# A change to a kernel

A Trainium2 kernel in Tile for eight cores. Each change is traced through the code before it is run; then its result is given, and at the end why.

## The reference

~~~python
import jax, jax.numpy as jnp
from jax import lax
import numpy as np
D_MODEL = 1024
BATCH = 1
SEQ = 1024
DEPTH = 1
CHUNK = 64
N_META = 16
D_MIX = D_MODEL
D_ATTN = D_MIX // 2
HEAD_DIM = 64
N_HEADS = D_ATTN // HEAD_DIM
D_POOL = D_MIX - D_ATTN
POOL_WINDOWS = (2, 4, 8, 16)
N_POOL_GROUPS = len(POOL_WINDOWS)
POOL_GROUP_DIM = D_POOL // N_POOL_GROUPS
D_IN = 3 * D_ATTN + N_HEADS + D_POOL
D_FF = ((8 * D_MODEL + 3 * 256 - 1) // (3 * 256)) * 256
Q_BLOCK = 128
EPS = 1e-6
kernel_name = "hymba_fox_poolformer_block"
def _rmsnorm(x, w):
    x32 = x.astype(jnp.float32)
    y = x32 * lax.rsqrt(jnp.mean(x32 * x32, axis=-1, keepdims=True) + EPS)
    return (y * w.astype(jnp.float32)).astype(x.dtype)
def _forgetting_attention(q, k, v, cum_logf):
    L = q.shape[2]
    scale = HEAD_DIM ** -0.5
    outs = []
    for q0 in range(0, L, Q_BLOCK):
        q1 = min(q0 + Q_BLOCK, L)
        qb = q[:, :, q0:q1]
        kp = k[:, :, :q1]
        vp = v[:, :, :q1]
        s = jnp.einsum("bhqd,bhkd->bhqk", qb, kp).astype(jnp.float32) * scale
        s = s + (cum_logf[:, :, q0:q1, None] - cum_logf[:, :, None, :q1])
        t_idx = jnp.arange(q0, q1)[:, None]
        s_idx = jnp.arange(q1)[None, :]
        s = jnp.where(s_idx <= t_idx, s, -jnp.inf)
        p = jax.nn.softmax(s, axis=-1).astype(v.dtype)
        outs.append(jnp.einsum("bhqk,bhkd->bhqd", p, vp))
    return jnp.concatenate(outs, axis=2)
def _trailing_mean_minus_self(u, window):
    L = u.shape[1]
    cs = jnp.concatenate([jnp.zeros_like(u[:, :1]), jnp.cumsum(u, axis=1)], axis=1)
    t = jnp.arange(L)
    lo = jnp.maximum(t + 1 - window, 0)
    total = cs[:, 1:] - cs[:, lo]
    count = (t + 1 - lo).astype(jnp.float32)[None, :, None]
    return total / count - u
def _layer(h, norm1_w, w_in, b_fgate, q_norm_w, k_norm_w, w_pool, pool_scale,
           w_out, norm2_w, w_gate, w_up, w_down):
    B, L, _ = h.shape
    n1 = _rmsnorm(h, norm1_w)
    proj = n1 @ w_in.astype(h.dtype)
    q, k, v, fg, u = jnp.split(
        proj, [D_ATTN, 2 * D_ATTN, 3 * D_ATTN, 3 * D_ATTN + N_HEADS], axis=-1)
    q = _rmsnorm(q.reshape(B, L, N_HEADS, HEAD_DIM), q_norm_w).transpose(0, 2, 1, 3)
    k = _rmsnorm(k.reshape(B, L, N_HEADS, HEAD_DIM), k_norm_w).transpose(0, 2, 1, 3)
    v = v.reshape(B, L, N_HEADS, HEAD_DIM).transpose(0, 2, 1, 3)
    log_f = jax.nn.log_sigmoid((fg + b_fgate.astype(fg.dtype)).astype(jnp.float32))
    cum_logf = jnp.cumsum(log_f.transpose(0, 2, 1), axis=-1)
    a_out = _forgetting_attention(q, k, v, cum_logf)
    a_out = a_out.transpose(0, 2, 1, 3).reshape(B, L, D_ATTN)
    u32 = u.astype(jnp.float32)
    pooled = jnp.stack(
        [_trailing_mean_minus_self(u32[..., g * POOL_GROUP_DIM:(g + 1) * POOL_GROUP_DIM], w)
         for g, w in enumerate(POOL_WINDOWS)], axis=2).astype(h.dtype)
    p_out = jnp.einsum("blgc,gcd->blgd", pooled, w_pool.astype(h.dtype)).reshape(B, L, D_POOL)
    p_out = p_out * pool_scale.astype(h.dtype)
    mix = jnp.concatenate([a_out, p_out], axis=-1) @ w_out.astype(h.dtype)
    h = h + mix
    n2 = _rmsnorm(h, norm2_w)
    ffn = (jax.nn.silu(n2 @ w_gate.astype(h.dtype)) * (n2 @ w_up.astype(h.dtype))) @ w_down.astype(h.dtype)
    return h + ffn
def setup_float32(seed: int = 0) -> dict:
    key = jax.random.key(0)
    ks = jax.random.split(key, 16)
    x = jax.random.normal(ks[0], (BATCH, SEQ, D_MODEL), jnp.float32)
    meta_tokens = jax.random.normal(ks[1], (N_META, D_MODEL), jnp.float32)
    norm1_w = 1.0 + 0.05 * jax.random.normal(ks[2], (DEPTH, D_MODEL), jnp.float32)
    w_in = jax.random.normal(ks[3], (DEPTH, D_MODEL, D_IN), jnp.float32) * D_MODEL ** -0.5
    w_in = w_in.at[:, :, 3 * D_ATTN:3 * D_ATTN + N_HEADS].multiply(0.1)
    b_fgate = 2.0 + 2.0 * jax.random.uniform(ks[4], (DEPTH, N_HEADS), jnp.float32)
    q_norm_w = 1.0 + 0.05 * jax.random.normal(ks[5], (DEPTH, HEAD_DIM), jnp.float32)
    k_norm_w = 1.0 + 0.05 * jax.random.normal(ks[6], (DEPTH, HEAD_DIM), jnp.float32)
    w_pool = jax.random.normal(ks[7], (DEPTH, N_POOL_GROUPS, POOL_GROUP_DIM, POOL_GROUP_DIM),
                               jnp.float32) * POOL_GROUP_DIM ** -0.5
    pool_scale = 1.0 + 0.1 * jax.random.normal(ks[8], (DEPTH, D_POOL), jnp.float32)
    w_out = jax.random.normal(ks[9], (DEPTH, D_MIX, D_MODEL), jnp.float32) * D_MIX ** -0.5
    norm2_w = 1.0 + 0.05 * jax.random.normal(ks[10], (DEPTH, D_MODEL), jnp.float32)
    w_gate = jax.random.normal(ks[11], (DEPTH, D_MODEL, D_FF), jnp.float32) * D_MODEL ** -0.5
    w_up = jax.random.normal(ks[12], (DEPTH, D_MODEL, D_FF), jnp.float32) * D_MODEL ** -0.5
    w_down = jax.random.normal(ks[13], (DEPTH, D_FF, D_MODEL), jnp.float32) * D_FF ** -0.5
    return {"x": x, "meta_tokens": meta_tokens, "norm1_w": norm1_w, "w_in": w_in,
            "b_fgate": b_fgate, "q_norm_w": q_norm_w, "k_norm_w": k_norm_w,
            "w_pool": w_pool, "pool_scale": pool_scale, "w_out": w_out,
            "norm2_w": norm2_w, "w_gate": w_gate, "w_up": w_up, "w_down": w_down}
def reference_float32(x, meta_tokens, norm1_w, w_in, b_fgate, q_norm_w, k_norm_w, w_pool,
              pool_scale, w_out, norm2_w, w_gate, w_up, w_down):
    B = x.shape[0]
    meta = jnp.broadcast_to(meta_tokens.astype(x.dtype)[None], (B, N_META, D_MODEL))
    h = jnp.concatenate([meta, x], axis=1)
    for layer in range(DEPTH):
        h = _layer(h, norm1_w[layer], w_in[layer], b_fgate[layer], q_norm_w[layer],
                   k_norm_w[layer], w_pool[layer], pool_scale[layer], w_out[layer],
                   norm2_w[layer], w_gate[layer], w_up[layer], w_down[layer])
    return h[:, N_META:]
_drawn_inputs = setup_float32
def setup_float32(seed=0):
    import zlib
    import numpy as np
    out = dict(_drawn_inputs(seed))
    spreads = {}
    factors = {'q_norm_w': 6.835, 'k_norm_w': 6.639}
    for name, (base, spread) in spreads.items():
        noise = np.random.default_rng([zlib.crc32(name.encode()), seed]).standard_normal(out[name].shape)
        drawn = base * np.exp(spread * noise) if base else spread * noise
        out[name] = __import__('jax').numpy.asarray(drawn.astype(out[name].dtype))
    for name, factor in factors.items():
        out[name] = (out[name] * factor).astype(out[name].dtype)
    return out
def setup_inputs():
    return {k: jnp.asarray(v).astype(jnp.bfloat16) for k, v in setup_float32(0).items()}
def reference(**inputs):
    out = reference_float32(**{k: v.astype(jnp.float32) for k, v in inputs.items()})
    return jax.tree.map(lambda v: v.astype(jnp.bfloat16), out)
~~~

## The kernel

This version passes the check below.

~~~python
import numpy as np
import ml_dtypes
from concourse import bass, mybir
from concourse.libnrt import PhysicalAddress, get_dma_mask_from_physical, logical_to_physical_core_id
BF = mybir.dt.bfloat16
F32 = mybir.dt.float32
AF = mybir.ActivationFunctionType
ALU = mybir.AluOpType
AX = mybir.AxisListType.X
EPS = 1e-6
NEG = -1e30
WINDOWS = (2, 4, 8, 16)
NHOLD = 15
def input_shard_spec():
    every = ("core_a", "core_b", "hbm")
    return {"x": (None, every, None), "b_fgate": (None, every), "w_gate": (None, None, "hbm"),
            "w_up": (None, None, "hbm"), "w_down": (None, "hbm", None)}
def _tables():
    ident = np.eye(128, dtype=np.float32)
    k = np.arange(128)[:, None]
    t = np.arange(128)[None, :]
    mask_q = np.where(t > k, NEG, 0.0)
    mask_k = np.where(k > t, NEG, 0.0)
    cst = np.concatenate([ident, mask_q, mask_k], 1).astype(ml_dtypes.bfloat16)
    bands = []
    for r in range(8):
        w = WINDOWS[r // 2]
        a0 = np.where((k <= t) & (k > t - w), 1.0 / w, 0.0) - ident
        a1 = np.where(k - 128 > t - w, 1.0 / w, 0.0)
        bands.append(np.concatenate([a0, a1], 1))
    band = np.stack(bands).astype(ml_dtypes.bfloat16)
    tri = np.where(k <= t, 0.0, -1.0)
    f = np.concatenate([tri, np.ones((128, 128))], 1).astype(np.float32)
    return cst, band, f
def kernel(tc, ins, outs):
    nc = tc.nc
    out = outs[0]
    x = ins["x"][0]
    meta = ins["meta_tokens"]
    w_in = ins["w_in"][0]
    w_pool = ins["w_pool"][0]
    w_out = ins["w_out"][0]
    w_gate = ins["w_gate"][0]
    w_up = ins["w_up"][0]
    w_down = ins["w_down"][0]
    DFF = w_gate.shape[1]
    NF = DFF // 128
    cst_np, band_np, f_np = _tables()
    t_cst = nc.inline_tensor(cst_np)
    t_band = nc.inline_tensor(band_np)
    t_f = nc.inline_tensor(f_np)
    SYNC = mybir.DependencyInfo(mybir.DependencyClass.Sync, mybir.DependencyReason.DATA)
    with tc.sbuf_pool(name="cst", bufs=1) as cp, \
            tc.sbuf_pool(name="wts", bufs=1) as wp, \
            tc.sbuf_pool(name="work", bufs=2) as sp, \
            tc.psum_pool(name="ps", bufs=2) as pp:
        def T(shape, dt, name):
            return cp.tile(shape, dt, name=name)
        def PS(shape, dt, tag):
            return pp.tile(shape, dt, name="ps" + tag, tag=tag, bufs={"A": 5, "S": 3}[tag])
        rP = T([64, 8, 128], BF, "rP")
        rT = T([128, 4, 128], BF, "rT")
        hxo = T([128, 1024], BF, "hxo")
        hxp = T([128, 1024], BF, "hxp")
        rso = T([128, 1], F32, "rso")
        rsp = T([128, 1], F32, "rsp")
        cst = T([128, 384], BF, "cst")
        band = T([128, 256], BF, "band")
        ftab = T([128, 256], F32, "ftab")
        ident = cst[:, 0:128]
        eps = T([128, 1], F32, "eps")
        one = T([128, 1], F32, "one")
        xo = T([128, 1024], BF, "xo")
        xm = T([16, 1024], BF, "xm")
        w1 = T([128, 8, 257], BF, "w1")
        prn = T([1, 1024], BF, "prn")
        onr = T([1, 128], BF, "onr")
        n2r = T([128, 1024], BF, "n2r")
        prm = T([6, 128], BF, "prm")
        prb = T([128, 6], BF, "prb")
        prf = T([128, 6], F32, "prf")
        bfv = T([128, 1], BF, "bfv")
        bfl = T([128, 1], F32, "bfl")
        wk = T([128, 1], F32, "wk")
        wpl = T([64, 8, 128], BF, "wpl")
        qk = T([128, 9, 2, 128], BF, "qk")
        vu = T([128, 9, 3, 64], BF, "vu")
        mp = [T([128, 128], BF, f"mp{j}") for j in range(3)]
        zm = T([128, 9], F32, "zm")
        lf = T([128, 9], F32, "lf")
        incl = T([128, 9], F32, "incl")
        zero9 = T([128, 9], F32, "zero9")
        kT = T([128, 9, 128], BF, "kT")
        qT = T([128, 8, 128], BF, "qT")
        aT = T([64, 8, 128], BF, "aT")
        poT = T([64, 8, 128], BF, "poT")
        r0 = T([16, 1], F32, "r0")
        rown = T([128, 1], F32, "rown")
        woP = wp.tile([128, 4, 1024], BF, name="woP")
        woA = wp.tile([128, 4, 1024], BF, name="woA")
        ep_cm = tc.sbuf_pool(name="early", bufs=1)
        ep = ep_cm.__enter__()
        xTa = [ep.tile([128, 8, 512], BF, name=f"xTa{h}") for h in range(2)]
        cc_cm = tc.collective(replica_groups=[list(range(8))],
                              shared_outs=[e[:] for e in xTa] + [rP[:], rT[:], hxp[:], rsp[:]], sems=5)
        with cc_cm as cc, tc.manual_schedule():
            nc.scalar.preload_act_table_set("natural_log_exp_and_others")
            def loadw(eng, pid, n, c0):
                return eng.dma_start(out=w1[:, :, n * 64:n * 64 + 64],
                                     in_=w_in[:, bass.ds(pid * 64 + c0, 64)].rearrange("(k p) n -> p k n", p=128))
            nc.sync.dma_start(out=xo[:], in_=x[:, :])
            nc.gpsimd.dma_start(out=cst[:], in_=t_cst[:, :])
            nc.scalar.dma_start(out=prn[:], in_=ins["norm1_w"][0:1, :])
            nc.gpsimd.dma_start(out=xm[:], in_=meta[:, :])
            nc.vector.memset(prm[:], 0.0)
            nc.vector.memset(onr[:], 1.0)
            pid_s = nc.sync.partition_id()
            for n, c0 in enumerate((0, 512, 1024, 1544)):
                loadw(nc.sync, pid_s, n, c0)
            nc.sync.dma_start(out=w1[:, :, 256:257],
                              in_=w_in[:, bass.ds(pid_s + 1536, 1)].rearrange("(k p) n -> p k n", p=128))
            nc.gpsimd.dma_start(out=bfv[:], in_=ins["b_fgate"][0:1, 0:1].to_broadcast([128, 1]))
            nc.gpsimd.dma_start(out=prm[0:4, :], in_=ins["pool_scale"][0].rearrange("(k p) -> k p", p=128))
            nc.gpsimd.dma_start(out=prm[4:5, 0:64], in_=ins["q_norm_w"][0:1, :])
            nc.gpsimd.dma_start(out=prm[5:6, 0:64], in_=ins["k_norm_w"][0:1, :])
            xT0 = ep.tile([128, 8, 128], BF, name="xT0")
            nc.vector.memset(xT0[:], 0.0)
            nc.vector.memset(eps[:], EPS)
            nc.vector.memset(one[:], 1.0)
            nc.vector.memset(zero9[:], 0.0)
            nc.vector.memset(wk[:], 1.0)
            nc.vector.memset(qk[:], 0.0)
            nc.vector.memset(qk[:, :, 0, 64:66], 1.0)
            nc.vector.memset(qk[:, :, 1, 96:97], -1.0)
            nc.vector.memset(qk[:, :, 0, 67:68], 1.0)
            nc.vector.memset(qk[0:112, 0, 1, 67:68], NEG)
            nc.vector.memset(vu[:, :, 1, :], 1.0)
            for m_ in mp:
                nc.vector.memset(m_[:], 0.0)
            bulk = []
            def load(dst, src):
                d = nc.sync.dma_start(out=dst, in_=src)
                prev = bulk[-3] if len(bulk) >= 3 else xsend
                tc.add_manual_dep(d.ins, prev.ins.name, SYNC, reason="pace")
                bulk.append(d)
                return d
            FC = [(c, min(512, DFF - c)) for c in range(0, DFF, 512)]
            wgu = [wp.tile([128, 2, 8, n], BF, name=f"wgu{c}") for c, n in FC]
            wdn = wp.tile([128, NF, 1024], BF, name="wdn")
            todo = []
            for h in range(2):
                s = slice(2 * h, 2 * h + 2)
                todo.append((woP[:, s, :], w_out[512 + 256 * h:768 + 256 * h].rearrange("(g d) n -> d g n", d=128)))
            wA = w_out[0:512].rearrange("(p a) n -> p a n", a=4)
            for h in range(2):
                todo.append((woA[:, :, h * 512:h * 512 + 512], wA[:, :, h * 512:h * 512 + 512]))
            wd = w_down.rearrange("(f p) n -> p f n", p=128)
            for (c, n), wt in zip(FC, wgu):
                for h, w in ((0, w_gate), (1, w_up)):
                    for kk in (0, 4):
                        todo.append((wt[:, h, kk:kk + 4, 0:n],
                                     w[kk * 128:kk * 128 + 512, c:c + n].rearrange("(k p) n -> p k n", p=128)))
            for f in range(0, NF, 3):
                todo.append((wdn[:, f:min(f + 3, NF), :], wd[:, f:min(f + 3, NF), :]))
            def invroot(dst, ss, n):
                lnx = sp.tile([n, 1], F32, name="lnx", bufs=2)
                nc.scalar.activation(lnx[:], ss, AF.Ln, bias=eps[0:n, :], scale=1.0 / 1024)
                nc.scalar.activation(dst, lnx[:], AF.Exp, scale=-0.5)
            def warm(n):
                ps = PS([128, 384], F32, "A")
                for _ in range(n):
                    nc.tensor.matmul(ps[:], lhsT=ident, rhs=cst[:], start=True, stop=True)
            n1b = []
            for h in range(2):
                n1b.append(PS([128, 512], F32, "A"))
                nc.tensor.matmul(n1b[h][:], lhsT=onr[:], rhs=prn[:, h * 512:h * 512 + 512], start=True, stop=True)
            warm(3)
            ssx = sp.tile([128, 2], F32, name="ssx", bufs=1)
            jka = ep.tile([128, 512], BF, name="jka")
            jkv = ep.tile([128, 512], BF, name="jkv")
            nc.scalar.activation(jka[:], xo[:, 0:512], AF.Square, accum_out=ssx[:, 0:1])
            nc.vector.scalar_tensor_tensor(jkv[:], xo[:, 512:1024], 1.0, xo[:, 512:1024], ALU.mult, ALU.mult,
                                           accum_out=ssx[:, 1:2])
            sst = sp.tile([128, 1], F32, name="sst", bufs=1)
            nc.vector.tensor_tensor(sst[:], ssx[:, 0:1], ssx[:, 1:2], ALU.add)
            invroot(rown[:], sst[:], 128)
            jkm = ep.tile([16, 1024], BF, name="jkm")
            ssm = sp.tile([16, 1], F32, name="ssm", bufs=1)
            nc.scalar.activation(jkm[:], xm[:], AF.Square, accum_out=ssm[:])
            xn = ep.tile([128, 1024], BF, name="xn")
            xTo = ep.tile([128, 8, 128], BF, name="xTo")
            for h in range(2):
                c = slice(h * 512, h * 512 + 512)
                nc.vector.scalar_tensor_tensor(xn[:, c], xo[:, c], rown[:, 0:1], n1b[h][:], ALU.mult, ALU.mult)
            for h in range(2):
                pt = PS([128, 4, 128], BF, "S")
                for k in range(4):
                    nc.tensor.transpose(pt[:, k, :], xn[:, (4 * h + k) * 128:(4 * h + k + 1) * 128], ident)
                xsend = (nc.vector.tensor_copy if h else nc.scalar.copy)(xTo[:, 4 * h:4 * h + 4, :], pt[:])
                inc = cc.remote_dma_broadcast_einops(xTa[h][:], xTo[:, 4 * h:4 * h + 4, :].rearrange("p k t -> p (k t)"),
                                                     remote_sem=cc.sems[h], repeat="R p f -> S p R f")
            for h in range(2):
                cc.wait_inc(cc.sems[h], inc, acquire=[xTa[h][:]])
            invroot(r0[:], ssm[:], 16)
            warm(5)
            xmn = ep.tile([16, 1024], BF, name="xmn")
            for h in range(2):
                c = slice(h * 512, h * 512 + 512)
                nc.vector.scalar_tensor_tensor(xmn[:, c], xm[:, c], r0[:, 0:1], n1b[h][0:16, :], ALU.mult, ALU.mult)
            pt = PS([128, 8, 16], BF, "S")
            for k in range(8):
                nc.tensor.transpose(pt[:, k, :], xmn[:, k * 128:(k + 1) * 128], ident[0:16, 0:16])
            nc.vector.tensor_copy(xT0[:, :, 112:128], pt[:])
            nc.gpsimd.dma_start(out=ftab[:], in_=t_f[:, :])
            pid_g = nc.gpsimd.partition_id()
            nc.gpsimd.dma_start(out=band[:], in_=t_band[bass.ds(pid_g, 1), :, :].rearrange("o p f -> p (o f)"))
            nc.gpsimd.dma_start(out=n2r[:], in_=ins["norm2_w"][0:1, :].to_broadcast([128, 1024]))
            nc.gpsimd.dma_start(out=wpl[:], in_=w_pool.rearrange("g (h c) d -> c (g h) d", c=64))
            def params():
                pr = PS([128, 6], BF, "S")
                nc.tensor.transpose(pr[:], prm[:], ident[0:6, 0:6])
                nc.vector.tensor_copy(prb[:], pr[:])
                nc.vector.tensor_copy(prf[:], pr[:])
                nc.vector.scalar_tensor_tensor(wk[0:64, :], prf[0:64, 4:5], 0.125, prf[0:64, 5:6], ALU.mult, ALU.mult)
            pps = {}
            pf = ep.tile([128, 9, 257], F32, name="pf")
            def half(b, h):
                if h == 0:
                    pps[b] = PS([128, 257], F32, "A")
                for k in range(4):
                    lhsT = xT0[:, 4 * h + k, :] if b == 0 else xTa[h][:, b - 1, k * 128:k * 128 + 128]
                    nc.tensor.matmul(pps[b][:], lhsT=lhsT, rhs=w1[:, 4 * h + k, :],
                                     start=(h == 0 and k == 0), stop=(h == 1 and k == 3))
            def project(b):
                half(b, 1)
                nc.scalar.copy(pf[:, b, :], pps[b][:])
                nc.gpsimd.tensor_copy(vu[:, b, 0:3:2, :], pf[:, b, 128:256].rearrange("p (a c) -> p a c", a=2))
            npair = {}
            def norm1(b0, b1):
                n = b1 - b0
                pqk = pf[:, b0:b1, 0:128].rearrange("p b (a c) -> p b a c", a=2)
                sq = ep.tile([128, n, 2, 64], F32, name="sq", tag="sq", bufs=2)
                nc.vector.tensor_tensor(sq[:], pqk, pqk, ALU.mult)
                ss = sp.tile([128, n, 2], F32, name="ssqk", tag="ssqk", bufs=3)
                nc.vector.reduce_sum(ss[:], sq[:], AX)
                npair[b0] = ss
            def norm2(b0, b1):
                n = b1 - b0
                ln = sp.tile([128, n, 2], F32, name="lnqk", tag="lnqk", bufs=3)
                nc.scalar.activation(ln[:], npair[b0][:], AF.Ln, bias=eps[:], scale=1.0 / 64)
                rs = sp.tile([128, n, 2], F32, name="rsqk", tag="rsqk", bufs=3)
                nc.scalar.activation(rs[:], ln[:], AF.Exp, scale=-0.5)
                npair[b0] = rs
            def norm3(b0, b1):
                n = b1 - b0
                pqk = pf[:, b0:b1, 0:128].rearrange("p b (a c) -> p b a c", a=2)
                (nc.gpsimd if b0 >= 5 else nc.vector).tensor_tensor(qk[:, b0:b1, :, 0:64], pqk,
                                        npair[b0][:].unsqueeze(3).to_broadcast([128, n, 2, 64]), ALU.mult)
            def gate0(b0, b1):
                n = b1 - b0
                s = slice(b0, b1)
                fg = pf[:, s, 256:257].rearrange("p b o -> p (b o)")
                az = sp.tile([128, n], F32, name="az", bufs=1)
                nc.scalar.activation(az[:], fg, AF.Abs, bias=bfl[:, 0:1])
                e = sp.tile([128, n], F32, name="e", bufs=1)
                nc.scalar.activation(e[:], az[:], AF.Exp, scale=-1.0)
                l1 = sp.tile([128, n], F32, name="l1", tag="l1", bufs=2)
                nc.scalar.activation(l1[:], e[:], AF.Ln, bias=one[:])
                nc.vector.tensor_scalar(zm[:, s], fg, bfl[:, 0:1], 0.0, ALU.add, ALU.min)
                npair["l", b0] = l1
            def gate1(b0, b1):
                s = slice(b0, b1)
                nc.vector.tensor_tensor(lf[:, s], zm[:, s], npair["l", b0][:], ALU.subtract)
                nc.vector.tensor_tensor_scan(incl[:, s], lf[:, s], zero9[:, s],
                                             0.0 if b0 == 0 else incl[:, b0 - 1:b0], ALU.add, ALU.add)
            def gate2(b0, b1):
                s = slice(b0, b1)
                pc = PS([128, b1 - b0], F32, "S")
                nc.tensor.matmul(pc[:], lhsT=ftab[:, 0:128], rhs=lf[:, s], start=True, stop=False)
                nc.tensor.matmul(pc[:], lhsT=ftab[:, 128:256], rhs=incl[:, s], start=False, stop=True)
                hi = qk[:, s, 1, 64:65].rearrange("p b o -> p (b o)")
                lo = qk[:, s, 1, 65:66].rearrange("p b o -> p (b o)")
                nc.vector.tensor_scalar(hi, pc[:], -1.0, None, ALU.mult)
                nc.vector.scalar_tensor_tensor(lo, pc[:], -1.0, hi, ALU.mult, ALU.subtract)
            def flipk(b0, b1):
                pk = PS([128, b1 - b0, 128], BF, "S")
                for j in range(b1 - b0):
                    nc.tensor.transpose(pk[:, j, :], qk[:, b0 + j, 1, :], ident)
                nc.vector.tensor_scalar(kT[:, b0:b1, :], pk[:], wk[:, 0:1], None, ALU.mult)
            def flipq(q0, q1):
                pq = PS([128, q1 - q0, 128], BF, "S")
                for j in range(q1 - q0):
                    nc.tensor.transpose(pq[:, j, :], qk[:, q0 + j + 1, 0, :], ident)
                nc.scalar.copy(qT[:, q0:q1, :], pq[:])
            kTf = kT[:].rearrange("p b t -> p (b t)")
            def rowmax(i):
                end = 128 * (i + 2)
                diag = 128 * (i + 1)
                cuts = list(range(112, end, 512)) + [end]
                m = mp[2 if i == 3 else i % 2]
                mxp = sp.tile([128, 4], F32, name="mxp", bufs=2)
                for j in range(len(cuts) - 1):
                    a, e = cuts[j], cuts[j + 1]
                    s = PS([128, 512], F32, "A")
                    d0 = max(a, diag)
                    nc.tensor.matmul(s[:, 0:e - a], lhsT=qT[:, i, :], rhs=kTf[:, a:e],
                                     start=True, stop=d0 >= e)
                    if d0 < e:
                        nc.tensor.matmul(s[:, d0 - a:e - a], lhsT=ident, rhs=cst[:, 128 + d0 - diag:128 + e - diag],
                                         start=False, stop=True)
                    if len(cuts) == 2:
                        nc.vector.reduce_max(m[:, 96:97], s[:, 0:e - a], AX)
                    else:
                        nc.vector.reduce_max(mxp[:, j:j + 1], s[:, 0:e - a], AX)
                if len(cuts) > 2:
                    nc.vector.reduce_max(m[:, 96:97], mxp[:, 0:len(cuts) - 1], AX)
            def flipm(i):
                pm = PS([128, 128], BF, "S")
                nc.tensor.transpose(pm[:], mp[2 if i == 3 else i % 2][:], ident)
                nc.vector.tensor_copy(qT[96:97, i, :], pm[96:97, :])
            pTs, pvs, rcs = {}, {}, {}
            def probs(i):
                pT = sp.tile([128, 9, 128], BF, name="pT", bufs=3)
                pTs[i] = pT
                for g in range(0, i + 2, 4):
                    n = min(4, i + 2 - g)
                    s = PS([128, 4, 128], F32, "A")
                    for j in range(n):
                        d = g + j == i + 1
                        nc.tensor.matmul(s[:, j, :], lhsT=kT[:, g + j, :], rhs=qT[:, i, :],
                                         start=True, stop=not d)
                        if d:
                            nc.tensor.matmul(s[:, j, :], lhsT=ident, rhs=cst[:, 256:384],
                                             start=False, stop=True)
                    nc.scalar.activation(pT[:, g:g + n, :], s[:, 0:n, :], AF.Exp)
            def values(i):
                pT = pTs[i]
                pv = PS([128, 128], F32, "S")
                pvs[i] = pv
                for b in range(i + 2):
                    nc.tensor.matmul(pv[:], lhsT=vu[:, b, 0:2, :].rearrange("p a c -> p (a c)"), rhs=pT[:, b, :],
                                     start=(b == 0), stop=(b == i + 1))
                ls = sp.tile([64, 128], F32, name="ls", bufs=2)
                nc.scalar.activation(ls[:], pv[64:128, :], AF.Ln)
                rc = sp.tile([64, 128], F32, name="rc", bufs=2)
                nc.scalar.activation(rc[:], ls[:], AF.Exp, scale=-1.0)
                rcs[i] = rc
            def divide(i):
                return nc.vector.tensor_tensor(aT[:, i, :], pvs[i][0:64, :], rcs[i][:], ALU.mult)
            def pooled(i0):
                ps = PS([64, 4, 128], F32, "A")
                for j in range(4):
                    i = i0 + j
                    nc.tensor.matmul(ps[:, j, :], lhsT=vu[:, i + 1, 2, :], rhs=band[:, 0:128], start=True, stop=False)
                    nc.tensor.matmul(ps[:, j, :], lhsT=vu[:, i, 2, :], rhs=band[:, 128:256], start=False, stop=True)
                nc.scalar.copy(poT[:, i0:i0 + 4, :], ps[:])
            nc.gpsimd.tensor_copy(bfl[:], bfv[:])
            warm(2)
            half(0, 0)
            params()
            project(0)
            nc.vector.memset(pf[0:112, 0, 256:257], 1e4)
            warm(3)
            for b in range(1, 6):
                half(b, 0)
            norm1(0, 1)
            norm2(0, 1)
            norm3(0, 1)
            project(1)
            project(2)
            norm1(1, 3)
            project(3)
            project(4)
            norm2(1, 3)
            gate0(0, 5)
            norm1(3, 5)
            project(5)
            norm3(1, 3)
            norm2(3, 5)
            gate1(0, 5)
            half(6, 0)
            project(6)
            norm3(3, 5)
            half(7, 0)
            project(7)
            gate2(0, 5)
            half(8, 0)
            project(8)
            norm1(5, 7)
            flipk(0, 5)
            norm2(5, 7)
            flipq(0, 4)
            norm3(5, 7)
            norm1(7, 9)
            gate0(5, 9)
            norm2(7, 9)
            norm3(7, 9)
            gate1(5, 9)
            for t_ in todo[:NHOLD]:
                load(*t_)
            rowmax(0)
            gate2(5, 9)
            rowmax(1)
            flipm(0)
            flipk(5, 9)
            rowmax(2)
            flipq(4, 8)
            pooled(0)
            ep_cm.__exit__(None, None, None)
            flipm(1)
            probs(0)
            rowmax(7)
            flipm(2)
            probs(1)
            values(0)
            pooled(4)
            inc = cc.remote_dma_broadcast_einops(rP[:], poT[:].rearrange("p s t -> p (s t)"), remote_sem=cc.sems[2],
                                                 rearrange="R p (S t) -> S p R t")
            cc.wait_inc(cc.sems[2], inc, acquire=[rP[:]])
            probs(2)
            flipm(7)
            rowmax(6)
            divide(0)
            values(1)
            probs(7)
            flipm(6)
            rowmax(5)
            divide(1)
            values(2)
            probs(6)
            values(7)
            flipm(5)
            rowmax(4)
            divide(2)
            divide(7)
            probs(5)
            values(6)
            flipm(4)
            rowmax(3)
            divide(6)
            probs(4)
            values(5)
            flipm(3)
            divide(5)
            pp_ = PS([128, 4, 128], F32, "S")
            for g in range(4):
                for h in range(2):
                    nc.tensor.matmul(pp_[:, g, :], lhsT=wpl[:, 2 * g + h, :], rhs=rP[:, 2 * g + h, :],
                                     start=(h == 0), stop=(h == 1))
            pcT = T([128, 4, 128], BF, "pcT")
            nc.vector.tensor_tensor(pcT[:], pp_[:], prb[:, 0:4].unsqueeze(2).to_broadcast([128, 4, 128]), ALU.mult)
            probs(3)
            values(4)
            divide(4)
            values(3)
            last_div = divide(3)
            hp = [PS([128, 256], F32, "A") for _ in range(4)]
            for q in range(4):
                c = slice(q * 256, q * 256 + 256)
                nc.tensor.matmul(hp[q][:], lhsT=ident, rhs=xo[:, c], start=True, stop=False)
                for g in range(4):
                    nc.tensor.matmul(hp[q][:], lhsT=pcT[:, g, :], rhs=woP[:, g, c], start=False, stop=False)
            inc = cc.remote_dma_broadcast_einops(rT[:], aT[:].rearrange("p s t -> p (s t)"), remote_sem=cc.sems[3],
                                                 rearrange="R (b a) (S t) -> S (R b) a t", sizes={"a": 4})
            cc.wait_inc(cc.sems[3], inc, acquire=[rT[:]])
            for n_, t_ in enumerate(todo[NHOLD:]):
                d = load(*t_)
                if n_ == 0:
                    tc.add_manual_dep(d.ins, last_div.ins.name, SYNC, reason="after the exchange")
            lp_cm = tc.sbuf_pool(name="late", bufs=1, reuse_waits="tile")
            lp = lp_cm.__enter__()
            for q in range(4):
                for a in range(4):
                    nc.tensor.matmul(hp[q][:], lhsT=rT[:, a, :],
                                     rhs=woA[:, a, q * 256:q * 256 + 256], start=False, stop=(a == 3))
            hb = lp.tile([128, 1024], BF, name="hb")
            hs = lp.tile([128, 1024], F32, name="hs")
            hT = hxo[:].rearrange("p (k t) -> p k t", k=8)
            ss2 = lp.tile([128, 4], F32, name="ss2")
            for q in range(4):
                c = slice(q * 256, q * 256 + 256)
                nc.vector.tensor_tensor(hb[:, c], hp[q][:], n2r[:, c], ALU.mult)
                pt = PS([128, 2, 128], BF, "S")
                for k in range(2):
                    nc.tensor.transpose(pt[:, k, :], hb[:, (q * 2 + k) * 128:(q * 2 + k + 1) * 128], ident)
                nc.scalar.copy(hT[:, q * 2:q * 2 + 2, :], pt[:])
            for q in range(4):
                jk2 = lp.tile([128, 256], BF, name="jk2", bufs=1)
                nc.scalar.activation(jk2[:], hp[q][:], AF.Square, accum_out=ss2[:, q:q + 1])
            ss3 = lp.tile([128, 1], F32, name="ss3")
            nc.vector.reduce_sum(ss3[:], ss2[:], AX)
            ln2 = lp.tile([128, 1], F32, name="ln2")
            nc.scalar.activation(ln2[:], ss3[:], AF.Ln, bias=eps[:], scale=1.0 / 1024)
            last_exp = nc.scalar.activation(rso[:], ln2[:], AF.Exp, scale=-0.5)
            silu_set = nc.scalar.preload_act_table_set("silu_and_others")
            tc.add_manual_dep(silu_set.ins, last_exp.ins.name, SYNC, reason="set change")
            for arm in tc.SwitchCoreId([mybir.EngineType.Pool], n=512):
                rank = arm.logical % 8
                phys = logical_to_physical_core_id(arm.logical - rank + (rank ^ 1), arm.node_id_4, trn_type="TRN2")
                pa = PhysicalAddress.from_phys(phys)
                me = int(arm) % 128
                mask = get_dma_mask_from_physical(me, phys)
                for dst, src in ((hxp, hxo), (rsp, rso)):
                    cc.remote_dma(dst[:], src[:], remote_sem=cc.sems[4], pid=pa.pnc, routing_id=pa.rid,
                                  dma_engine_mask=mask)
                back = bin(get_dma_mask_from_physical(phys % 128, me)).count("1")
                cc.wait_inc(cc.sems[4], 2 * back, acquire=[hxp[:], rsp[:]])
            acT = lp.tile([128, NF, 256], BF, name="acT")
            OC = [(c, 256) for c in range(0, 1024, 256)]
            ev = [lp.tile([128, 8, n], BF, name=f"ev{c}") for c, n in OC]
            pin = [lp.tile([128, n], BF, name=f"pin{c}") for c, n in OC]
            pout = [lp.tile([128, n], BF, name=f"pout{c}") for c, n in OC]
            rsB = [lp.tile([128, 128], F32, name=f"rsB{b}") for b in range(2)]
            def spread(blk):
                dg = lp.tile([128, 128], F32, name="dg", bufs=1)
                nc.vector.tensor_scalar(dg[:], ident, (rso, rsp)[blk][:, 0:1], None, ALU.mult)
                pr = PS([128, 128], F32, "S")
                nc.tensor.matmul(pr[:], lhsT=ftab[:, 128:256], rhs=dg[:], start=True, stop=True)
                nc.scalar.copy(rsB[blk][:], pr[:])
            def gateup(f, n, blk):
                hx = (hxo, hxp)[blk]
                ps = PS([128, 2, 2, 128], F32, "A")
                for h in range(2):
                    for i in range(n):
                        c = (f + i) * 128
                        for k in range(8):
                            nc.tensor.matmul(ps[:, h, i, :], lhsT=wgu[c // 512][:, h, k, c % 512:c % 512 + 128],
                                             rhs=hx[:, k * 128:k * 128 + 128], start=(k == 0), stop=(k == 7))
                return ps
            def gated(f, n, blk, ps):
                rb = rsB[blk][:].unsqueeze(1).to_broadcast([128, n, 128])
                g = lp.tile([128, 2, 128], F32, name="g", bufs=2)
                nc.vector.tensor_tensor(g[:, 0:n, :], ps[:, 0, 0:n, :], rb, ALU.mult)
                nc.scalar.activation(g[:, 0:n, :], g[:, 0:n, :], AF.Silu)
                u = lp.tile([128, 2, 128], F32, name="u", bufs=2)
                nc.vector.tensor_tensor(u[:, 0:n, :], ps[:, 1, 0:n, :], rb, ALU.mult)
                nc.gpsimd.tensor_tensor(acT[:, f:f + n, blk * 128:blk * 128 + 128], u[:, 0:n, :], g[:, 0:n, :], ALU.mult)
            FP = [(f, min(2, NF - f)) for f in range(0, NF, 2)]
            units = [(*p, 0) for p in FP[:3]] + [(*p, 1) for p in FP] + [(*p, 0) for p in FP[3:]]
            held = []
            for n_, u_ in enumerate(units):
                held.append((*u_, gateup(*u_)))
                if n_ == 0:
                    for q in range(4):
                        nc.vector.tensor_copy(hs[:, q * 256:q * 256 + 256], hp[q][:])
                    continue
                if n_ in (1, 3):
                    spread(u_[2])
                while held:
                    gated(*held.pop(0))
                if 1 < n_ < 6:
                    nc.vector.memset(ev[n_ - 2][:], 0.0)
        with tc.collective(replica_groups=[list(range(8))],
                           shared_outs=[e[:] for e in ev] + [p[:] for p in pin], sems=8) as c2, \
                tc.manual_schedule():
            c2.wait_entry_barrier(synchronizes=[e[:] for e in ev])
            def arms():
                for arm in tc.SwitchCoreId([mybir.EngineType.Pool], n=512):
                    rank = arm.logical % 8
                    base = arm.logical - rank
                    me = int(arm) % 128
                    def to(r):
                        phys = logical_to_physical_core_id(base + r, arm.node_id_4, trn_type="TRN2")
                        pa = PhysicalAddress.from_phys(phys)
                        back = bin(get_dma_mask_from_physical(phys % 128, me)).count("1")
                        return dict(pid=pa.pnc, routing_id=pa.rid,
                                    dma_engine_mask=get_dma_mask_from_physical(me, phys)), back
                    yield rank, to
            def down(c, blk):
                c0, n = OC[c]
                po = PS([128, n], F32, "A")
                for f in range(NF):
                    nc.tensor.matmul(po[:], lhsT=acT[:, f, blk * 128:blk * 128 + 128],
                                     rhs=wdn[:, f, c0:c0 + n], start=(f == 0), stop=(f == NF - 1))
                return po
            def share(c):
                po = down(c, 1)
                nc.scalar.copy(pout[c][:], po[:])
                for rank, to in arms():
                    kw, back = to(rank ^ 1)
                    c2.remote_dma(pin[c][:], pout[c][:], remote_sem=c2.sems[4 + c], **kw)
                    c2.wait_inc(c2.sems[4 + c], back, acquire=[pin[c][:]])
            def gather(c):
                cs = slice(OC[c][0], sum(OC[c]))
                po = down(c, 0)
                nc.vector.tensor_tensor(hs[:, cs], hs[:, cs], pin[c][:], ALU.add)
                nc.vector.tensor_tensor(ev[c][:, 0, :], po[:], hs[:, cs], ALU.add)
                for rank, to in arms():
                    if rank == 0:
                        c2.wait_inc(c2.sems[c], 3 * 16 + 4 * 8, acquire=[ev[c][:]])
                    else:
                        kw, back = to(0)
                        c2.remote_dma(ev[c][:, rank], ev[c][:, 0], remote_sem=c2.sems[c], **kw)
                nc.sync.dma_start(out=out[0, :, cs].rearrange("(r p) f -> p r f", p=128), in_=ev[c][:])
            share(0)
            share(1)
            gather(0)
            share(2)
            gather(1)
            share(3)
            gather(2)
            gather(3)
            lp_cm.__exit__(None, None, None)
~~~

## The check

Each version is built for the chip and then run in the instruction-level simulator with its race detector on. The run must end, and the outputs must be finite and agree with the reference within bounds. A version can fail by a data race, a semaphore race, a deadlock, NaN or inf, wrong values, a read of memory that it has not written, or a refusal by the build. The simulator fills memory that was never written with NaN and refuses most reads of bytes that still belong to an earlier tile. Tile gives a tile its slot at its first write; tiles of one tag take their slots in the order in which the code first writes them, while other ready work may be reordered; a deadlock over slots is found when the kernel is built.

## Change 1, to the kernel above

~~~diff
--- before.py
+++ after.py
@@ -14,7 +14,7 @@
 def input_shard_spec():
     every = ("core_a", "core_b", "hbm")
     return {"x": (None, every, None), "b_fgate": (None, every), "w_gate": (None, None, "hbm"),
-            "w_up": (None, None, "hbm"), "w_down": (None, "hbm", None)}
+            "w_up": (None, None, "hbm"), "w_down": (None, None, "hbm")}
 def _tables():
     ident = np.eye(128, dtype=np.float32)
     k = np.arange(128)[:, None]
@@ -31,7 +31,10 @@
     band = np.stack(bands).astype(ml_dtypes.bfloat16)
     tri = np.where(k <= t, 0.0, -1.0)
     f = np.concatenate([tri, np.ones((128, 128))], 1).astype(np.float32)
-    return cst, band, f
+    half = np.zeros((8, 128, 2), np.float32)
+    half[0::2, :, 0] = 1.0
+    half[1::2, :, 1] = 1.0
+    return cst, band, f, half
 def kernel(tc, ins, outs):
     nc = tc.nc
     out = outs[0]
@@ -45,10 +48,11 @@
     w_down = ins["w_down"][0]
     DFF = w_gate.shape[1]
     NF = DFF // 128
-    cst_np, band_np, f_np = _tables()
+    cst_np, band_np, f_np, half_np = _tables()
     t_cst = nc.inline_tensor(cst_np)
     t_band = nc.inline_tensor(band_np)
     t_f = nc.inline_tensor(f_np)
+    t_half = nc.inline_tensor(half_np)
     SYNC = mybir.DependencyInfo(mybir.DependencyClass.Sync, mybir.DependencyReason.DATA)
     with tc.sbuf_pool(name="cst", bufs=1) as cp, \
             tc.sbuf_pool(name="wts", bufs=1) as wp, \
@@ -64,6 +68,9 @@
         hxp = T([128, 1024], BF, "hxp")
         rso = T([128, 1], F32, "rso")
         rsp = T([128, 1], F32, "rsp")
+        acp = T([128, NF, 256], BF, "acp")
+        hsp = T([128, 512], F32, "hsp")
+        sel = T([128, 2], F32, "sel")
         cst = T([128, 384], BF, "cst")
         band = T([128, 256], BF, "band")
         ftab = T([128, 256], F32, "ftab")
@@ -102,7 +109,7 @@
         ep = ep_cm.__enter__()
         xTa = [ep.tile([128, 8, 512], BF, name=f"xTa{h}") for h in range(2)]
         cc_cm = tc.collective(replica_groups=[list(range(8))],
-                              shared_outs=[e[:] for e in xTa] + [rP[:], rT[:], hxp[:], rsp[:]], sems=5)
+                              shared_outs=[e[:] for e in xTa] + [rP[:], rT[:], hxp[:], rsp[:], acp[:], hsp[:]], sems=7)
         with cc_cm as cc, tc.manual_schedule():
             nc.scalar.preload_act_table_set("natural_log_exp_and_others")
             def loadw(eng, pid, n, c0):
@@ -146,7 +153,7 @@
                 return d
             FC = [(c, min(512, DFF - c)) for c in range(0, DFF, 512)]
             wgu = [wp.tile([128, 2, 8, n], BF, name=f"wgu{c}") for c, n in FC]
-            wdn = wp.tile([128, NF, 1024], BF, name="wdn")
+            wdn = wp.tile([128, 2, NF, 512], BF, name="wdn")
             todo = []
             for h in range(2):
                 s = slice(2 * h, 2 * h + 2)
@@ -154,14 +161,17 @@
             wA = w_out[0:512].rearrange("(p a) n -> p a n", a=4)
             for h in range(2):
                 todo.append((woA[:, :, h * 512:h * 512 + 512], wA[:, :, h * 512:h * 512 + 512]))
-            wd = w_down.rearrange("(f p) n -> p f n", p=128)
             for (c, n), wt in zip(FC, wgu):
                 for h, w in ((0, w_gate), (1, w_up)):
                     for kk in (0, 4):
                         todo.append((wt[:, h, kk:kk + 4, 0:n],
                                      w[kk * 128:kk * 128 + 512, c:c + n].rearrange("(k p) n -> p k n", p=128)))
-            for f in range(0, NF, 3):
-                todo.append((wdn[:, f:min(f + 3, NF), :], wd[:, f:min(f + 3, NF), :]))
+            mine = (pid_s % 2) * (NF * 128)
+            for h, r0_ in ((0, mine), (1, NF * 128 - mine)):
+                for f in range(0, NF, 4):
+                    n = min(4, NF - f)
+                    todo.append((wdn[:, h, f:f + n, :],
+                                 w_down[bass.ds(r0_ + f * 128, n * 128), :].rearrange("(f p) n -> p f n", p=128)))
             def invroot(dst, ss, n):
                 lnx = sp.tile([n, 1], F32, name="lnx", bufs=2)
                 nc.scalar.activation(lnx[:], ss, AF.Ln, bias=eps[0:n, :], scale=1.0 / 1024)
@@ -214,6 +224,7 @@
             nc.gpsimd.dma_start(out=ftab[:], in_=t_f[:, :])
             pid_g = nc.gpsimd.partition_id()
             nc.gpsimd.dma_start(out=band[:], in_=t_band[bass.ds(pid_g, 1), :, :].rearrange("o p f -> p (o f)"))
+            nc.gpsimd.dma_start(out=sel[:], in_=t_half[bass.ds(pid_g, 1), :, :].rearrange("o p f -> p (o f)"))
             nc.gpsimd.dma_start(out=n2r[:], in_=ins["norm2_w"][0:1, :].to_broadcast([128, 1024]))
             nc.gpsimd.dma_start(out=wpl[:], in_=w_pool.rearrange("g (h c) d -> c (g h) d", c=64))
             def params():
@@ -494,22 +505,31 @@
             last_exp = nc.scalar.activation(rso[:], ln2[:], AF.Exp, scale=-0.5)
             silu_set = nc.scalar.preload_act_table_set("silu_and_others")
             tc.add_manual_dep(silu_set.ins, last_exp.ins.name, SYNC, reason="set change")
-            for arm in tc.SwitchCoreId([mybir.EngineType.Pool], n=512):
-                rank = arm.logical % 8
-                phys = logical_to_physical_core_id(arm.logical - rank + (rank ^ 1), arm.node_id_4, trn_type="TRN2")
-                pa = PhysicalAddress.from_phys(phys)
-                me = int(arm) % 128
-                mask = get_dma_mask_from_physical(me, phys)
-                for dst, src in ((hxp, hxo), (rsp, rso)):
-                    cc.remote_dma(dst[:], src[:], remote_sem=cc.sems[4], pid=pa.pnc, routing_id=pa.rid,
-                                  dma_engine_mask=mask)
-                back = bin(get_dma_mask_from_physical(phys % 128, me)).count("1")
-                cc.wait_inc(cc.sems[4], 2 * back, acquire=[hxp[:], rsp[:]])
+            def arms():
+                for arm in tc.SwitchCoreId([mybir.EngineType.Pool], n=512):
+                    rank = arm.logical % 8
+                    base = arm.logical - rank
+                    me = int(arm) % 128
+                    def to(r):
+                        phys = logical_to_physical_core_id(base + r, arm.node_id_4, trn_type="TRN2")
+                        pa = PhysicalAddress.from_phys(phys)
+                        back = bin(get_dma_mask_from_physical(phys % 128, me)).count("1")
+                        return dict(pid=pa.pnc, routing_id=pa.rid,
+                                    dma_engine_mask=get_dma_mask_from_physical(me, phys)), back
+                    yield rank, to
+            def swap(sem, pairs, total=0, acquire=()):
+                for rank, to in arms():
+                    kw, back = to(rank ^ 1)
+                    for dst, src in pairs:
+                        cc.remote_dma(dst, src, remote_sem=cc.sems[sem], **kw)
+                    if total:
+                        cc.wait_inc(cc.sems[sem], total * back, acquire=list(acquire))
+            swap(4, ((hxp[:], hxo[:]), (rsp[:], rso[:])), 2, (hxp[:], rsp[:]))
             acT = lp.tile([128, NF, 256], BF, name="acT")
             OC = [(c, 256) for c in range(0, 1024, 256)]
-            ev = [lp.tile([128, 8, n], BF, name=f"ev{c}") for c, n in OC]
-            pin = [lp.tile([128, n], BF, name=f"pin{c}") for c, n in OC]
-            pout = [lp.tile([128, n], BF, name=f"pout{c}") for c, n in OC]
+            ev = [lp.tile([128, 8, 256], BF, name=f"ev{e}") for e in range(4)]
+            hown = lp.tile([128, 512], F32, name="hown")
+            hoth = lp.tile([128, 512], F32, name="hoth")
             rsB = [lp.tile([128, 128], F32, name=f"rsB{b}") for b in range(2)]
             def spread(blk):
                 dg = lp.tile([128, 128], F32, name="dg", bufs=1)
@@ -534,9 +554,9 @@
                 nc.scalar.activation(g[:, 0:n, :], g[:, 0:n, :], AF.Silu)
                 u = lp.tile([128, 2, 128], F32, name="u", bufs=2)
                 nc.vector.tensor_tensor(u[:, 0:n, :], ps[:, 1, 0:n, :], rb, ALU.mult)
-                nc.gpsimd.tensor_tensor(acT[:, f:f + n, blk * 128:blk * 128 + 128], u[:, 0:n, :], g[:, 0:n, :], ALU.mult)
+                nc.vector.tensor_tensor(acT[:, f:f + n, blk * 128:blk * 128 + 128], u[:, 0:n, :], g[:, 0:n, :], ALU.mult)
             FP = [(f, min(2, NF - f)) for f in range(0, NF, 2)]
-            units = [(*p, 0) for p in FP[:3]] + [(*p, 1) for p in FP] + [(*p, 0) for p in FP[3:]]
+            units = [(*p, b) for b, ps_ in ((0, FP[:3]), (1, FP), (0, FP[3:])) for p in ps_]
             held = []
             for n_, u_ in enumerate(units):
                 held.append((*u_, gateup(*u_)))
@@ -548,56 +568,53 @@
                     spread(u_[2])
                 while held:
                     gated(*held.pop(0))
+                if n_ == 2:
+                    for d, a, b in ((hown, 0, 1), (hoth, 1, 0)):
+                        t = [lp.tile([128, 512], F32, name=f"t{k}", bufs=2) for k in range(2)]
+                        nc.scalar.activation(t[0][:], hs[:, 0:512], AF.Copy, scale=sel[:, a:a + 1])
+                        nc.scalar.activation(t[1][:], hs[:, 512:1024], AF.Copy, scale=sel[:, b:b + 1])
+                        nc.gpsimd.tensor_tensor(d[:], t[0][:], t[1][:], ALU.add)
+                    swap(5, ((hsp[:], hoth[:]),), 1, (hsp[:],))
                 if 1 < n_ < 6:
                     nc.vector.memset(ev[n_ - 2][:], 0.0)
-        with tc.collective(replica_groups=[list(range(8))],
-                           shared_outs=[e[:] for e in ev] + [p[:] for p in pin], sems=8) as c2, \
+                if n_ == 5:
+                    swap(6, ((acp[:, 0:6, :].rearrange("p f t -> p (f t)"), acT[:, 0:6, :].rearrange("p f t -> p (f t)")),))
+            swap(6, ((acp[:, 6:NF, :].rearrange("p f t -> p (f t)"), acT[:, 6:NF, :].rearrange("p f t -> p (f t)")),),
+                 2, (acp[:],))
+            pos = {}
+            def down(e, h):
+                blk, cq = divmod(e, 2)
+                if h == 0:
+                    pos[e] = PS([128, 256], F32, "A")
+                b = blk ^ h
+                for f in range(NF):
+                    nc.tensor.matmul(pos[e][:], lhsT=(acT, acp)[h][:, f, b * 128:b * 128 + 128],
+                                     rhs=wdn[:, h, f, cq * 256:cq * 256 + 256],
+                                     start=(h == 0 and f == 0), stop=(h == 1 and f == NF - 1))
+            for e in range(3):
+                down(e, 0)
+        with tc.collective(replica_groups=[list(range(8))], shared_outs=[e[:] for e in ev], sems=4) as c2, \
                 tc.manual_schedule():
             c2.wait_entry_barrier(synchronizes=[e[:] for e in ev])
-            def arms():
-                for arm in tc.SwitchCoreId([mybir.EngineType.Pool], n=512):
-                    rank = arm.logical % 8
-                    base = arm.logical - rank
-                    me = int(arm) % 128
-                    def to(r):
-                        phys = logical_to_physical_core_id(base + r, arm.node_id_4, trn_type="TRN2")
-                        pa = PhysicalAddress.from_phys(phys)
-                        back = bin(get_dma_mask_from_physical(phys % 128, me)).count("1")
-                        return dict(pid=pa.pnc, routing_id=pa.rid,
-                                    dma_engine_mask=get_dma_mask_from_physical(me, phys)), back
-                    yield rank, to
-            def down(c, blk):
-                c0, n = OC[c]
-                po = PS([128, n], F32, "A")
-                for f in range(NF):
-                    nc.tensor.matmul(po[:], lhsT=acT[:, f, blk * 128:blk * 128 + 128],
-                                     rhs=wdn[:, f, c0:c0 + n], start=(f == 0), stop=(f == NF - 1))
-                return po
-            def share(c):
-                po = down(c, 1)
-                nc.scalar.copy(pout[c][:], po[:])
-                for rank, to in arms():
-                    kw, back = to(rank ^ 1)
-                    c2.remote_dma(pin[c][:], pout[c][:], remote_sem=c2.sems[4 + c], **kw)
-                    c2.wait_inc(c2.sems[4 + c], back, acquire=[pin[c][:]])
-            def gather(c):
-                cs = slice(OC[c][0], sum(OC[c]))
-                po = down(c, 0)
-                nc.vector.tensor_tensor(hs[:, cs], hs[:, cs], pin[c][:], ALU.add)
-                nc.vector.tensor_tensor(ev[c][:, 0, :], po[:], hs[:, cs], ALU.add)
+            outv = out[0].rearrange("(a s p) f -> p a s f", a=4, s=2)
+            def gather(e):
+                blk, cq = divmod(e, 2)
+                down(e, 1)
+                res = (hown, hsp)[blk]
+                nc.vector.tensor_tensor(ev[e][:, 0, :], pos[e][:], res[:, cq * 256:cq * 256 + 256], ALU.add)
                 for rank, to in arms():
                     if rank == 0:
-                        c2.wait_inc(c2.sems[c], 3 * 16 + 4 * 8, acquire=[ev[c][:]])
+                        c2.wait_inc(c2.sems[e], 3 * 16 + 4 * 8, acquire=[ev[e][:]])
                     else:
                         kw, back = to(0)
-                        c2.remote_dma(ev[c][:, rank], ev[c][:, 0], remote_sem=c2.sems[c], **kw)
-                nc.sync.dma_start(out=out[0, :, cs].rearrange("(r p) f -> p r f", p=128), in_=ev[c][:])
-            share(0)
-            share(1)
+                        c2.remote_dma(ev[e][:, rank], ev[e][:, 0], remote_sem=c2.sems[e], **kw)
+                slots = ev[e][:].rearrange("p (a s) f -> p a s f", s=2)
+                for s, eng in ((0, nc.sync), (1, nc.scalar)):
+                    c0 = s * 512 + cq * 256
+                    eng.dma_start(out=outv[:, :, s ^ blk, c0:c0 + 256], in_=slots[:, :, s, :])
             gather(0)
-            share(2)
             gather(1)
-            share(3)
+            down(3, 0)
             gather(2)
             gather(3)
             lp_cm.__exit__(None, None, None)
~~~

### Trace

**Step 1. Inventory.**
- `input_shard_spec`: `w_down` is split on columns instead of rows.
- `_tables` and `t_half`: a new [8,128,2] f32 table, loaded to `sel`.
- Pool `cst`: new `acp` [128,11,256] BF, `hsp` [128,512] F32, `sel` [128,2] F32. `cc` has two more shared outs and 7 semaphores.
- `wdn`: now [128,2,NF,512], with six register-offset loads from `w_down`.
- `arms` moves into `cc`, and `swap` replaces the inline exchange on semaphore 4.
- Pool `late`: `pin` and `pout` go; `hown`, `hoth`, `t0`, `t1` come.
- `gated`: the last multiply moves from Pool to Vector.
- Unit loop: residual selection and `swap(5)` at trip 2, `swap(6)` at trip 5 and after the loop.
- `down`: two halves per PSUM tile, three tiles opened in `cc`, finished in `c2`.
- `c2`: 4 semaphores, no `share`, output by two DMAs per `gather`.

**Step 2. Weight shapes and rows.** D_FF is (8959 // 768) * 256 = 2816. `w_gate` keeps 1408 columns per core, so NF = 11. `w_down` is now [2816, 512]. `mine` is 0 on even cores and 1408 on odd ones. h=0 starts at `mine`, h=1 at `NF * 128 - mine`. For f = 0, 4, 8 the counts are 4, 4, 3; the highest end is 1408 + 1024 + 384 = 2816, in bounds. Is `pid_s % 2` the "hbm" index? `hbm` is last in `every`, and `pid` already selects the head matching `b_fgate` sharded by `every`, so it is the least significant digit. The register belongs to `nc.sync`, which issues `load`. The arithmetic `%` and `int - expr` is not shown elsewhere in the code, a small build risk.

**Step 3. Load list.** It was 4 + 12 + 4 = 20 entries and is now 4 + 12 + 6 = 22. `NHOLD` = 15 leaves seven for the later loop: the last `wgu` piece and the six `wdn` pieces. All 22 regions of `wdn` and the others are written before use, since `todo[NHOLD:]` runs to its end. `bulk[-3]` pacing only looks backwards.

**Step 4. Space.** Per partition, the new `cst` pool is about 50.6 KB, `wts` 83,968 bytes (`wdn` is 22,528 either way), and `work` about 9.3 KB. `late` has `hb` 2048, `hs` 4096, `jk2` 512, `acT` 5632, `ev` 16384, `hown`+`hoth` 4096, `t0`+`t1` 8192, `rsB` 1024, `dg` 512, `g`+`u` 4096: about 46.6 KB, more than `early`. The sum is about 190.5 KB against roughly 213,000 usable bytes (the SBUF page of the Trainium skill gives about 208 KiB). It fits with over 20 KB spare.

**Step 5. Residual halves.** Table rows 0::2 have column 0 set, so an even core has sel = (1,0), an odd core (0,1). `hown` uses (a,b) = (0,1): even gets `hs[:, 0:512]`, odd gets `hs[:, 512:1024]`. `hoth` uses (1,0): the opposite half. Is `hs` complete at trip 2? Its four copies are at `n_ == 0`. `sel` is loaded by the Pool DMA next to `band`. The zeros multiply finite data. `AF.Copy` with a [128,1] scale pointer is within what the ScalarE pages describe (scale may be a per-partition pointer; copy is filler in every set), so the Silu set stays valid. The sum is a Pool add on SBUF only, legal. `t0` and `t1` have two buffers for two trips, so no slot is even recycled.

**Step 6. swap(5).** Each core sends `hoth` to `hsp` of `rank ^ 1`. The peer's other half is this core's column half, for the peer's tokens: what `blk` 1 needs. Each side sends before it waits, and the wait is 1 * `back` on semaphore 5, met only by that single send. `hsp` has its own `cst` slot with no earlier tenant, so an early arrival overwrites nothing local. No cycle: the send needs Vector and Scalar work that precedes it in each queue.

**Step 7. Activations over swap(6).** Units by hand: n 0–2 are block 0, f = 0, 2, 4; n 3–8 are block 1, f = 0 to 10; n 9–11 are block 0, f = 6, 8, 10. Is `acT[:, 0:6, :]` complete at n = 5? Block 0 f 0–5 finished at n = 2 and block 1 f = 4 is gated at n = 5 before the swap, since `held` is emptied first. Yes. The last part 6:11 goes after n = 11, when all is written. Later writes of `acT` touch 6:11 only while 0:6 may be in flight. Semaphore 6 receives two sends and is waited once at `2 * back`, the total. The DMA page warns that an intermediate count on a shared semaphore proves nothing; here the wait is for the full sum of both, and `acp[:]` is acquired whole. `spread` still runs at n = 1 and 3 before its block is gated.

**Step 8. Vector multiply.** `u` and `g` are F32 SBUF tiles starting at partition 0, so the two-input quadrant hazard does not apply. `g` comes from Scalar's Silu and is tracked by Tile.

**Step 9. down.** For `blk` = 0, h = 0 reads `acT` block 0 (own tokens, own D_FF half) with `wdn[:, 0]`. h = 1 reads `acp` block 1: the peer's block 1 is this core's tokens, on the peer's D_FF half, with `wdn[:, 1]`, the other rows. For `blk` = 1, h = 1 reads `acp` block 0, the peer's own tokens. The contraction is whole at 22 matmuls, `start` on the first only and `stop` on the last.

**Step 10. PSUM groups kept open.** Do three open groups clear each other? Each `PS([128, 256], F32, "A")` is padded to its own bank, and the PSUM page limits `first_mm` to the one bank. Tag A has 5 slots: e = 0, 1, 2 open, then 3 opens after `gather(1)`. At most four are live even if none is released, so no wait cycle. The tiles come from the outer pool `pp`, which survives the change from `cc` to `c2`. `acT`, `acp`, `wdn`, `hown`, `hsp` outlive it too.

**Step 11. gather and output.** Rank r writes `ev[e][:, 0, :]` and sends to slot r on rank 0. Rank 0 waits `3 * 16 + 4 * 8` per semaphore; senders, masks and one send per rank are unchanged, so the count holds. Slot r = 2a + s holds columns s*512 + cq*256. Tokens are block r for `blk` 0 and r ^ 1 for `blk` 1, which is index `s ^ blk`. Example e = 2, s = 1: tokens of even ranks, columns 512:768, from odd ranks' `hsp`; right. Over e and s the eight DRAM regions are disjoint and cover [1024, 1024]. Shapes are [128,4,256] on both sides, partition in dim 0. Both the sync and scalar DMAs follow the acquired `ev[e]`. On other ranks unfilled slots hold the memset zeros: `ev` 0–3 is cleared at n = 2–5, before `c2`'s entry barrier.

**Step 12. Removed waits.** `pin` and its four semaphores vanish with their only readers in `gather`. `swap(4)` keeps both pairs and `2 * back` with the same acquire. `arms` and `swap` are defined before first call; `arms` is reused in `c2`.

**Step 13. Weighing.** No fault was followed to failure. The riskiest new access is the read of `acp` by `down(e, 1)`, closed by the `2 * back` wait that acquires `acp[:]`. The remaining risk lies in builder matters: register arithmetic for `mine`, and accumulation groups spanning two collectives. The forecast is a pass.

Verdict before the run: it passes the check (chance of passing: 82 in 100).

### Result

The version passed the check.

## Why change 1 passed

A near version gave wrong values:

~~~text
AssertionError: relative error 4.021615e-01 > 2e-2
assert 0.40216151845011827 < 0.02
~~~

From that version to this one:

~~~diff
--- before.py
+++ after.py
@@ -587,6 +587,7 @@
                 if h == 0:
                     pos[e] = PS([128, 256], F32, "A")
+                b = blk ^ h
                 for f in range(NF):
-                    nc.tensor.matmul(pos[e][:], lhsT=(acT, acp)[h][:, f, blk * 128:blk * 128 + 128],
+                    nc.tensor.matmul(pos[e][:], lhsT=(acT, acp)[h][:, f, b * 128:b * 128 + 128],
                                      rhs=wdn[:, h, f, cq * 256:cq * 256 + 256],
                                      start=(h == 0 and f == 0), stop=(h == 1 and f == NF - 1))
~~~

The easiest place to break was the token block chosen from the peer's activations. On each core `units` computes block 0 from `hxo`, its own tokens, and block 1 from `hxp`, the peer's. `swap(6, ...)` copies `acT` unpermuted into the peer's `acp`. Hence `acp` block 0 holds the peer's tokens and block 1 this core's.

In `down`, h = 0 multiplies `acT` by `wdn[:, 0]`, this core's half of D_FF; h = 1 multiplies `acp` by `wdn[:, 1]`, the other half. Both add into one `pos[e]`, so both must name the same tokens. `b = blk ^ h` does that: for blk 0 it gives block 0 then 1, for blk 1 block 1 then 0.

The near version differs only there. With `blk * 128` for both halves, every output added one token block's first half of the FFN contraction to another block's second half. All bytes were written, shapes legal, waits unchanged, so the values stayed finite and the message is a value error, `4.021615e-01 > 2e-2`.

The rule comes from the code: a symmetric swap of a buffer laid out as own/peer reverses the labels at the receiver.

On a chip. No chip run of this version is shown, and a pass in the simulator leaves that open.

The trace in hindsight. The forecast was right. Step 9 decided it: it followed both values of `blk` and found `acp` block 1 to be this core's tokens. Step 11 matched that to `s ^ blk` in the output.

One loose step: Step 6, "Each side sends before it waits". `cc.wait_inc` by default only declares the count and holds no engine; the reads of `hsp` in `gather(2)` and `gather(3)` wait for it.

The pass settles the doubts left in Steps 2 and 13: the build accepts the register arithmetic of `mine`, and accumulation groups may stay open from `cc` into `c2`.

To carry over. When two cores swap a buffer whose blocks are labelled own and peer, and both copies feed one accumulation, trace which tokens each block holds at the receiver and check that the block index flips for the received copy.
